# A change to a kernel

A Trainium2 kernel in raw Bass. Each change is traced through the code before it is run; then its result is given, and at the end why.

## The inputs

From the reference program:

~~~python
D_MODEL = 1024
BATCH = 1
SEQ = 128
DEPTH = 1
DEC_BATCH = 1
DEC_SEQ = 1024
PAST_LEN = 128
GRID_W = 64
ML_HEADS = 4
ML_DK = 128
ML_DV = 128
ML_WIDTH = ML_HEADS * ML_DV
HG_HEADS = 4
HG_DK = 128
HG_DV = 128
HG_WIDTH = HG_HEADS * HG_DV
AT_HEADS = 8
AT_KV_HEADS = 2
AT_GROUP = AT_HEADS // AT_KV_HEADS
AT_HD = 64
AT_WIDTH = AT_HEADS * AT_HD
N_BRANCH = 3
BRANCH_W = ML_WIDTH
FFN_HIDDEN = -(-8 * D_MODEL // (3 * 256)) * 256
CHUNK = 64
Q_BLOCK = 128
ROPE_THETA = 10000.0
EPS = 1e-6
IN_SIZES = (ML_HEADS * ML_DK, ML_HEADS * ML_DK, ML_WIDTH, ML_WIDTH, 2 * 2 * ML_HEADS,
            HG_HEADS * HG_DK, 2 * HG_HEADS * HG_DK, HG_WIDTH, HG_WIDTH,
            AT_HEADS * AT_HD, AT_KV_HEADS * AT_HD, AT_KV_HEADS * AT_HD, N_BRANCH * D_MODEL)
IN_COLS = 2 * ML_HEADS * ML_DK + 2 * ML_WIDTH + 4 * ML_HEADS + 3 * HG_HEADS * HG_DK + 2 * HG_WIDTH + (AT_HEADS + 2 * AT_KV_HEADS) * AT_HD + N_BRANCH * D_MODEL
~~~

The reference program's inputs, by name, type and shape:

~~~text
x_prompt: float32 [1, 128, 1024]
x_sample: float32 [1, 1024, 1024]
c: float32 [1, 1024]
cache_k: float32 [1, 1, 128, 2, 64]
cache_v: float32 [1, 1, 128, 2, 64]
state_ml_C: float32 [1, 1, 2, 4, 128, 128]
state_ml_n: float32 [1, 1, 2, 4, 128]
state_ml_m: float32 [1, 1, 2, 4]
state_hg_S: float32 [1, 1, 2, 4, 128, 128]
c_ctx: float32 [1024]
w_ada: float32 [1, 1024, 6144]
b_ada: float32 [1, 6144]
norm1_g: float32 [1, 1024]
norm2_g: float32 [1, 1024]
w_in: float32 [1, 1024, 8464]
ml_gate_b: float32 [1, 2, 2, 4]
ml_norm_g: float32 [1, 512]
hg_lb_logits: float32 [1, 2, 512]
hg_norm_g: float32 [1, 512]
q_norm_g: float32 [1, 64]
k_norm_g: float32 [1, 64]
w_branch: float32 [1, 3, 512, 1024]
w_out: float32 [1, 1024, 1024]
w_ffn_in: float32 [1, 1024, 5632]
w_ffn_out: float32 [1, 2816, 1024]
final_g: float32 [1024]
~~~

## The kernel

This version passes the check below. Parts that the changes do not touch are left out, as marked.

~~~python
from contextlib import ExitStack
import concourse.bass as bass
import numpy as np
from concourse import mybir
F32 = mybir.dt.float32
F32R = mybir.dt.float32r
I32 = mybir.dt.int32
BF16 = mybir.dt.bfloat16
ALU = mybir.AluOpType
ACT = mybir.ActivationFunctionType
AX = mybir.AxisListType
P = 128
D = 1024
KD = D // P
CTX, LAT = 128, 1024
T = CTX + LAT
NT = T // P
TH = T // 3
# ... lines 19 to 24 left out
FFN = 2816
NH = FFN // P
EPS = 1e-6
HALF = 256
UNIT = KD * HALF
NTB = 5
# ... lines 31 to 33 left out
GR = 32 + 4
# ... lines 35 to 37 left out
def three_passes(pe, out, lhs, rhs, first, last):
    for n, (a, b) in enumerate(HL):
        mm = pe.matmul(out, lhs[a], rhs[b], start=first and n == 0, stop=last and n == 2)
    return mm
class Core:
    pass
class Phase:
    def __init__(self, nc, tag):
        self.nc, self.tag, self.stack, self.sems = nc, tag, ExitStack(), []
    def __enter__(self):
        return self
    def __exit__(self, *a):
        self.stack.__exit__(*a)
        self.nc.clear_and_free_semaphores(self.sems)
        self.nc.all_engine_barrier()
    def sb(self, name, shape, dt=F32):
        return self.stack.enter_context(self.nc.sbuf_tensor(f"{self.tag}_{name}", shape, dt))
    def sem(self, name):
        handle = self.nc.alloc_semaphore(f"{self.tag}_{name}")
        self.sems.append(handle)
        return handle
    def block(self):
        return self.stack.enter_context(self.nc.Block())
class Chain:
    def __init__(self, eng, sem):
        self.eng, self.sem, self.n = eng, sem, 0
# ... lines 64 to 79 left out
        mm = pe.matmul(g.ps[r, bank, :], g.sc[:, k, :], w[:, k, :], start=k < 4, stop=k >= KD - 4)
# ... lines 81 to 83 left out
        mm = pe.matmul(cols[:, 8 * b + 2 * t:8 * b + 2 * t + 2], row[:, t * P:t * P + P], g.sel[:], start=True, stop=True)
# ... lines 85 to 87 left out
    bias = g.vcol[:, b0:b0 + 16].unsqueeze(2).broadcast_to([P, 16, 2])
# ... lines 89 to 93 left out
def front(nc, g):
    io, ps = g.io, g.ps
    WL = 2 * P
    WK = WL + 16
    NR = 2
    GROUPS = ((0, 1), (1, 4), (5, 4))
    with Phase(nc, "prj") as ph:
        with nc.sbuf_tensor("prj_xt", [P, NT, D], F32) as xt:
# ... lines 102 to 107 left out
        raw = [ph.sb(f"raw{i}", [P, UNIT]) for i in range(NR)]
        w = [[ph.sb(f"w{n}{i}", [P, KD * 512], F32R) for i in range(2)] for n in ("hi", "lo")]
        stage = ph.sb("tst", [P, 6 * 512])
        tst = [stage[:, 512 * i:512 * i + 512] for i in range(6)]
        junk = stage[:, 1024:2048]
# ... lines 113 to 115 left out
        ss, ms, rstd, half = (ph.sb(n, [P, NT]) for n in ("ss", "ms", "rstd", "half"))
        grow = ph.sb("grow", [98, 512])
        bias, m0 = ph.sb("bias", [GR, 2]), ph.sb("m0", [GR, 1])
# ... lines 119 to 122 left out
        rows_in, pool, squared, rstd_done = ph.sem("rows_in"), ph.sem("pool"), ph.sem("squared"), ph.sem("rstd_done")
        x_in = [ph.sem(f"x_in{i}") for i in range(4)]
# ... lines 125 to 134 left out
        dve, gin, cleared, kept, mg_done = (ph.sem(n) for n in ("dve", "gin", "cleared", "kept", "mg_done"))
# ... lines 136 to 162 left out
        block = ph.block()
        @block.sync
        def _(sp):
            def load(u, src, width):
                if u >= NR:
                    if kinds[u - NR] == "w":
                        sp.wait_ge(lo_done, w_count(u - NR))
                    else:
                        sp.wait_ge(ada_used, a_count(u - NR))
                sp.dma_start(raw[u % NR][:, 0:width], src).then_inc(raw_in[u % NR], 16)
# ... lines 173 to 229 left out
        def _(gp):
            gp.memset(g.ident[:], 0.0).then_inc(pool, 1)
            gp.memset(half[:], -0.5).then_inc(pool, 1)
            gp.wait_ge(pool, 1)
            gp.affine_select(out=g.ident[:], in_=g.ident[:], compare_op=ALU.not_equal, fill=1.0,
                             base=0, pattern=[[-1, P]], channel_multiplier=1).then_inc(ident_done, 1)
            gp.memset(g.sc[:], 0.0).then_inc(sc_clear, 1)
            gp.memset(mg[:], 0.0).then_inc(cleared, 1)
            for n, (t0, nt) in enumerate(GROUPS):
                gp.wait_ge(squared, t0 + nt)
                gp.tensor_scalar(ms[:, t0:t0 + nt], ss[:, t0:t0 + nt], 1.0 / D, EPS, ALU.mult, ALU.add).then_inc(pool, 1)
                gp.wait_ge(pool, 3 + n)
                gp.tensor_tensor(rstd[:, t0:t0 + nt], ms[:, t0:t0 + nt], half[:, t0:t0 + nt], ALU.pow).then_inc(rstd_done, 1)
            gp.wait_ge(turned, 24)
            gp.memset(keep[:], 1.0).then_inc(kept, 1)
            gp.wait_ge(kept, 1)
            gp.memset(keep[0:HEADS, 0:T:P], 0.0).then_inc(kept, 1)
            gp.memset(keep[32:GR, P - 1:T:P], 0.0).then_inc(kept, 1)
# ... lines 248 to 369 left out
            def square(i):
                if i:
                    act.wait_ge(squared, i)
                act.activation(junk, xt[:, i, :], ACT.Square, accum_out=ss[:, i:i + 1]).then_inc(squared, 1)
# ... lines 374 to 571 left out
        self.g, self.first, self.count, self.banks = g, first, count, banks
        self.raw = [ph.sb(f"graw{i}", [P, KD, P]) for i in range(2)]
        self.w = [[ph.sb(f"gw{n}{i}", [P, KD, P], F32R) for i in range(2)] for n in ("hi", "lo")]
# ... lines 575 to 577 left out
        self.hi, self.lo, self.mm, self.ev = (ph.sem(n) for n in ("ghi", "glo", "gmm", "gev"))
        self.at = {"PE": 0, "ACT": 0, "DVE": 0, "SP": 0}
    def _next(self, who, n, most):
        lo = self.at[who]
        self.at[who] = min(lo + n, most)
        return range(lo, self.at[who])
    def load(self, sp, n):
        for j in self._next("SP", n, self.count):
            if j >= 2:
                sp.wait_ge(self.lo, j - 1)
            src = self.g.io["w_bg"][self.first + j].rearrange("p (k n) -> p k n", k=KD)
            sp.dma_start(self.raw[j % 2][:], src).then_inc(self.raw_in[j % 2], 16)
# ... lines 590 to 633 left out
def mlstm(nc, g):
    io, ps = g.io, g.ps
    V1 = DK + 1
    SC, TR, CA, CB, YT, CT = range(6)
    OUT = (4, 0, 4)
    with Phase(nc, "mls") as ph:
# ... lines 640 to 655 left out
        ss, ms, rstd, half = (ph.sb(n, [P, NT]) for n in ("ss", "ms", "rstd", "half"))
# ... lines 657 to 659 left out
        sem = {n: ph.sem(n) for n in ("const", "r6", "wsl", "mol", "mask", "misc", "cols", "dx", "wsx", "qw", "smm", "pw",
                                      "kt", "kw", "cmm", "st", "omm", "dve", "y", "sq", "ss", "ms", "rstd", "yn", "ytm",
                                      "yte", "yout", "cout")}
        gates = Gates(g, ph, 0, 12, (6, 7))
        groups = range(3)
        block = ph.block()
# ... lines 666 to 725 left out
                gp.wait_ge(sem["ms"], h + 1)
                gp.tensor_tensor(rstd[:], ms[:], half[:], ALU.pow).then_inc(sem["rstd"], 1)
# ... lines 728 to 733 left out
                    pe.wait_ge(sem["pw"], 6 * h + 2 * n)
# ... lines 735 to 753 left out
            def out(h, n):
                s = h % 2
                if n == 2:
                    pe.wait_ge(sem["y"], 3 * h + 1)
                for d in range(2):
                    for j in range(3):
                        t = 3 * n + j
                        c = slice(t * P, t * P + P)
                        to = ps[:, OUT[n] + d, j * V1:j * V1 + V1]
                        mm = pe.matmul(to, ub[s][:, d, c], va[s][:, t, :], start=True, stop=t == 0)
                        if t:
                            mm = pe.matmul(to, wsb[:, d, c], st[:, d, t, :], start=False, stop=True)
                    mm.then_inc(sem["omm"], 1)
# ... lines 767 to 787 left out
                pe.wait_ge(sem["pw"], 6 * h + 6)
# ... lines 789 to 839 left out
                        act.wait_ge(sem["ss"], 3 * h + n)
# ... lines 841 to 843 left out
                act.wait_ge(sem["ss"], 3 * h + 3)
                act.activation(ms[:], ss[:], ACT.Copy, bias=EPS, scale=1.0 / DK).then_inc(sem["ms"], 1)
# ... lines 846 to 866 left out
        def _(v):
            link = Chain(v, sem["dve"])
            QS = DK ** -0.5
# ... lines 870 to 877 left out
                                               op0=ALU.mult, op1=ALU.mult).then_inc(sem["pw"], 1)
# ... lines 879 to 934 left out
                        v.wait_ge(sem["ms"], h)
                    v.tensor_reduce(ss[:, three], sq[:], AX.X, ALU.add).then_inc(sem["ss"], 1)
                gates.split(v, 2)
                v.wait_ge(sem["rstd"], h + 1)
# ... lines 939 to 947 left out
def hgrn(nc, g):
    io, ps = g.io, g.ps
    LEVELS = 8
    OUT = (4, 5, 6)
    with Phase(nc, "hgr") as ph:
# ... lines 953 to 964 left out
        ss, ms, rstd, half = (ph.sb(n, [P, NT]) for n in ("ss", "ms", "rstd", "half"))
# ... lines 966 to 968 left out
        sem = {n: ph.sem(n) for n in ("const", "mask", "hfl", "gates", "ini", "lmm", "pc", "upd", "far", "diag", "ktm", "kte",
                                      "smm", "dve", "omm", "sq", "ss", "ms", "rstd", "yn", "ytm", "yte", "yout", "cout", "st")}
        gates = Gates(g, ph, 12, 12, (7,))
        block = ph.block()
# ... lines 973 to 978 left out
            def load(h):
                s = h % 2
                if h >= 2:
                    sp.wait_ge(sem["yout"], 16 * (h - 1))
                tok = lambda c: g.tok_dram[:, h * P + c:h * P + c + P].rearrange("(t p) v -> p t v", p=P)
                for dst, src in ((q[s][:], g.feat_dram[(h + R_HQ) * P:(h + R_HQ) * P + P, :]),
                                 (va[s][:], tok(C_HI)), (hg[s][:], tok(C_HG)),
                                 (s0[s][:, 0, :], io["hg_s0"][0, h * P:h * P + P, :]),
                                 (s0[s][:, 1, :], io["hg_s0"][1, h * P:h * P + P, :]),
                                 (gn[s][:], io["hg_g"][h * P:h * P + P, :])):
                    sp.dma_start(dst, src).then_inc(loaded[s], 16)
# ... lines 990 to 1009 left out
        def _(gp):
            gp.memset(half[:], -0.5).then_inc(sem["const"], 1)
            gp.memset(ad[:], 0.0).then_inc(sem["const"], 1)
            gp.memset(am[:], 0.0).then_inc(sem["const"], 1)
            for h in range(HEADS):
                gp.wait_ge(sem["st"], 6 * h + 6)
                for d in range(2):
                    gp.dma_start(g.outs["hg_s"][d, h * P:h * P + P, :], st[:, d, 0, :]).then_inc(sem["cout"], 16)
                for n in range(3):
                    three = slice(3 * n, 3 * n + 3)
                    gp.wait_ge(sem["ms"], 3 * h + n + 1)
                    gp.tensor_tensor(rstd[:, three], ms[:, three], half[:, three], ALU.pow).then_inc(sem["rstd"], 1)
            gp.wait_ge(sem["cout"], 32 * HEADS)
# ... lines 1023 to 1133 left out
        def _(act):
# ... lines 1135 to 1140 left out
            def work(h):
# ... lines 1142 to 1166 left out
                for n in range(3):
                    for d in range(2):
                        m = 2 * n + d
                        first = 3 * n if d == 0 else 6 - 3 * n
# ... lines 1171 to 1178 left out
                    act.wait_ge(sem["ss"], 3 * h + n + 1)
                    act.activation(ms[:, 3 * n:3 * n + 3], ss[:, 3 * n:3 * n + 3], ACT.Copy, bias=EPS, scale=1.0 / DK
                                   ).then_inc(sem["ms"], 1)
# ... lines 1182 to 1199 left out
        def _(v):
# ... lines 1201 to 1209 left out
            def work(h):
# ... lines 1211 to 1240 left out
                for n in range(3):
                    for d in range(2):
                        m = 2 * n + d
                        first = 3 * n if d == 0 else 6 - 3 * n
# ... lines 1245 to 1271 left out
                        v.wait_ge(sem["ms"], 3 * h - 2 + n)
                    v.tensor_reduce(ss[:, three], sq[:], AX.X, ALU.add).then_inc(sem["ss"], 1)
# ... lines 1274 to 1279 left out
                    v.wait_ge(sem["rstd"], 3 * h + n + 1)
# ... lines 1281 to 1292 left out
def attention(nc, g):
    io, ps = g.io, g.ps
# ... lines 1295 to 1298 left out
    QS = HD ** -0.5
    with Phase(nc, "att") as ph:
# ... lines 1301 to 1304 left out
        kt = [ph.sb(f"kt{n}", [P, KV, NK * P], F32R) for n in ("hi", "lo")]
# ... lines 1306 to 1330 left out
        sem = {n: ph.sem(n) for n in names.split()}
        block = ph.block()
# ... lines 1333 to 1336 left out
        def _(sp):
            tok = lambda c, w: g.tok_dram[:, c:c + w].rearrange("(t p) v -> p t v", p=P)
            with nc.allow_non_contiguous_dma(reason="rows of 64 values"):
                sp.dma_start(kn[:].rearrange("p t h d -> p t (h d)"), tok(C_AK, KV * HD)).then_inc(sem["load"], 16)
# ... lines 1341 to 1364 left out
        def _(gp):
# ... lines 1366 to 1399 left out
        def _(pe):
# ... lines 1401 to 1458 left out
                    pe.wait_ge(sem["on"], n + 1)
# ... lines 1460 to 1465 left out
                pe.wait_ge(sem["on"], 2 * i + 1)
# ... lines 1467 to 1471 left out
            def group(i, kv, more):
# ... lines 1473 to 1511 left out
        def _(act):
# ... lines 1513 to 1528 left out
            for c in range(AH):
                act.activation(prc[:, c * P:c * P + P], ps[:, 4 + c // G, c % G * P:c % G * P + P], ACT.Exp,
                               bias=mxc[:, c:c + 1], scale=QS).then_inc(sem["cex"], 1)
# ... lines 1532 to 1547 left out
            def group(i, kv, more):
                n = 2 * i + kv
                if more:
                    queries(use(i, 0 if kv == 0 else 3), 1 - kv)
                for j in range(NT):
                    act.wait_ge(sem["s2"], 9 * n + j + 1)
                    act.wait_ge(sem["pv"], 9 * n + j + 1)
                    act.activation(pt[j % 3][:], ps[:, ST + j % 3, :], ACT.Exp, scale=QS).then_inc(sem["ex"], 1)
                    if j == 3 and kv == 0:
                        output(use(i, 1), i)
                if more:
                    shifts(use(i, 2 if kv == 0 else 4), 1 - kv)
# ... lines 1560 to 1569 left out
        def _(v):
# ... lines 1571 to 1573 left out
            v.wait_ge(sem["load"], 64)
# ... lines 1575 to 1646 left out
            v.sem_inc(sem["on"], 1)
# ... lines 1648 to 1656 left out
                                ALU.mult).then_inc(sem["on"], 1)
# ... lines 1658 to 1692 left out
def blend(nc, g):
    io, ps = g.io, g.ps
    KB, NB = 4, 3
    with Phase(nc, "mrg") as ph:
        ys = [g.ys0[:], g.zb[:, 0:8 * T].rearrange("p (k t) -> p k t", t=T)]
        raw = [g.wraw[:, 2048 * s:2048 * s + 2048] for s in range(2)]
# ... lines 1699 to 1706 left out
        free = g.merged[:].rearrange("p k t -> p (k t)")
        xin, x1, xs, hm = ([free[:, (2 * n + i) * D:(2 * n + i + 1) * D] for i in range(2)] for n in range(4))
        hm = [x.rearrange("p (k n) -> p k n", k=KD) for x in hm]
        junk = free[:, 8 * D:9 * D]
        ss, ms, rstd = (ph.sb(n, [P, NT]) for n in ("ss", "ms", "rstd"))
        half = ph.sb("half", [P, 1])
        y_in = [ph.sem(f"y_in{k}") for k in range(KB)]
        w_in = [ph.sem(f"w_in{i}") for i in range(2)]
        bg_in = [ph.sem(f"bg_in{i}") for i in range(4)]
        wo_in = [ph.sem(f"wo_in{i}") for i in range(4)]
        x_in = [ph.sem(f"x_in{i}") for i in range(2)]
        x_out = [ph.sem(f"x_out{i}") for i in range(2)]
        y_hi, y_lo, w_hi, w_lo, wo_hi, wo_lo = (ph.sem(n) for n in ("y_hi", "y_lo", "w_hi", "w_lo", "wo_hi", "wo_lo"))
        mm_done, taken, bg_sig, summed, m_hi, m_lo = (ph.sem(n) for n in ("mm_done", "taken", "bg_sig", "summed", "m_hi", "m_lo"))
        dve, g_in, o_mm, gated, x1_done, squared = (ph.sem(n) for n in ("dve", "g_in", "o_mm", "gated", "x1_done", "squared"))
        pool, rstd_done, xs_done, turned = (ph.sem(n) for n in ("pool", "rstd_done", "xs_done", "turned"))
        scaled, h_full, h_hi, h_lo = (ph.sem(n) for n in ("scaled", "h_full", "h_hi", "h_lo"))
        ahead, next_hi = ph.sem("ahead"), ph.sem("next_hi")
        block = ph.block()
        @block.sync
        def _(sp):
# ... lines 1728 to 1755 left out
        def _(gp):
            gp.memset(half[:], -0.5).then_inc(pool, 1)
            for n in range(8 * NB):
                if n >= 4:
                    gp.wait_ge(taken, n - 3)
                gp.dma_start(bg[n % 4], g.bg_dram[n * P:n * P + P, :]).then_inc(bg_in[n % 4], 16)
            for i in range(NT):
                gp.wait_ge(squared, i + 1)
                gp.tensor_scalar(ms[:, i:i + 1], ss[:, i:i + 1], 1.0 / D, EPS, ALU.mult, ALU.add).then_inc(pool, 1)
                gp.wait_ge(pool, i + 2)
                gp.tensor_tensor(rstd[:, i:i + 1], ms[:, i:i + 1], half[:], ALU.pow).then_inc(rstd_done, 1)
        @block.scalar
        def _(act):
            def branch_hi(n, k):
                act.wait_ge(y_in[k], 16 * n)
                act.activation(ys[n % 2][:, k, :], ys[n % 2][:, KB + k, :].bitcast(F32), ACT.Copy).then_inc(y_hi, 1)
            def weight_hi(n, s):
                act.wait_ge(w_in[s], 16 * n)
                act.wait_ge(mm_done, 8 * n + 4 * s - 4)
                act.activation(w[0][s], raw[s], ACT.Copy).then_inc(w_hi, 1)
            def out_hi(k):
                act.wait_ge(wo_in[k % 4], 16 * (k // 4) + 16)
                act.wait_ge(mm_done, 16 if k < 4 else 20 if k < 6 else 24)
                act.activation(wo[k][0], quarter[k % 4], ACT.Copy).then_inc(wo_hi, 1)
            def merged_hi(k):
                act.wait_ge(summed, k + 1)
                act.wait_ge(mm_done, 24)
                act.activation(h[0][:, k, :], g.merged[:, k, :], ACT.Copy).then_inc(m_hi, 1)
# ... lines 1784 to 1805 left out
            def square(i):
                act.wait_ge(x1_done, i + 1)
                act.dma_start(g.x1_dram[i * P:i * P + P, :], x1[i % 2]).then_inc(x_out[i % 2], 16)
                if i:
                    act.wait_ge(squared, i)
                act.activation(junk, x1[i % 2], ACT.Square, accum_out=ss[:, i:i + 1]).then_inc(squared, 1)
                act.wait_ge(rstd_done, i + 1)
                if i >= 2:
                    act.wait_ge(turned, i - 1)
                act.activation(xs[i % 2], x1[i % 2], ACT.Copy, scale=rstd[:, i:i + 1]).then_inc(xs_done, 1)
            def split(i):
                act.wait_ge(h_full, i + 1)
                act.activation(h[0][:, :, i * P:i * P + P], hm[i % 2][:], ACT.Copy).then_inc(h_hi, 1)
# ... lines 1819 to 1824 left out
            act.activation(g.wt[:, 0, :], raw[0], ACT.Copy).then_inc(next_hi, 1)
# ... lines 1826 to 1829 left out
        def _(v):
            link = Chain(v, dve)
            def branch_lo(n, k):
                x = ys[n % 2]
                v.wait_ge(y_hi, KB * (n - 1) + k + 1)
                v.tensor_tensor(x[:, KB + k, :], x[:, KB + k, :].bitcast(F32), x[:, k, :].bitcast(F32), ALU.subtract).then_inc(y_lo, 1)
            def weight_lo(n, s):
                v.wait_ge(w_hi, 2 * (n - 1) + s + 1)
                v.tensor_tensor(w[1][s], raw[s], w[0][s].bitcast(F32), ALU.subtract).then_inc(w_lo, 1)
            def out_lo(k):
                v.wait_ge(wo_hi, k + 1)
                v.tensor_tensor(wo[k][1], quarter[k % 4], wo[k][0].bitcast(F32), ALU.subtract).then_inc(wo_lo, 1)
            def merged_lo(k):
                v.wait_ge(m_hi, k + 1)
                if k == 4:
                    v.wait_ge(summed, KD)
                v.tensor_tensor(h[1][:, k, :], g.merged[:, k, :], h[0][:, k, :].bitcast(F32), ALU.subtract).then_inc(m_lo, 1)
            for n in range(NB):
                for t in range(8):
# ... lines 1849 to 1853 left out
                    into = g.merged[:, t, :]
                    dst = part[t % 2] if n else into
# ... lines 1856 to 1860 left out
                    if n == 2:
                        v.tensor_tensor(into, into, part[t % 2], ALU.add).then_inc(summed, 1)
# ... lines 1863 to 1879 left out
            v.wait_ge(g_in, 32)
            v.wait_ge(m_lo, KD)
            def residual(i):
                who = min(i, 1)
                v.wait_ge(o_mm, i + 1)
                if i >= 2:
                    v.wait_ge(x_out[i % 2], 16 * (i // 2))
                    v.wait_ge(xs_done, i - 1)
                v.tensor_tensor(x1[i % 2].rearrange("p (a n) -> p a n", a=2), ps[:, 2 * (i % 2):2 * (i % 2) + 2, :],
                                g1[:, who, :].rearrange("p (a n) -> p a n", a=2), ALU.mult).then_inc(gated, 1)
                v.wait_ge(gated, i + 1)
                v.wait_ge(x_in[i % 2], 16 * (i // 2) + 16)
                v.tensor_tensor(x1[i % 2], x1[i % 2], xin[i % 2], ALU.add).then_inc(x1_done, 1)
            def modulated(i):
                who = min(i, 1)
# ... lines 1895 to 1902 left out
            def split(i):
                v.wait_ge(h_hi, i + 1)
                v.tensor_tensor(h[1][:, :, i * P:i * P + P], hm[i % 2], h[0][:, :, i * P:i * P + P].bitcast(F32),
                                ALU.subtract).then_inc(h_lo, 1)
# ... lines 1907 to 1918 left out
        def _(pe):
            for m in range(8 * NB):
# ... lines 1921 to 1923 left out
                if n and t % 4 == 0:
                    pe.wait_ge(w_lo, 2 * (n - 1) + s + 1)
                if m >= 2:
                    pe.wait_ge(taken, m - 1)
                ws = [x[s].rearrange("p (k n) -> p k n", k=KB) for x in w]
                for c in range(3):
                    for k in range(KB):
                        mm = three_passes(pe, ps[:, 3 * (t % 2) + c, 0:TH], [x[:, k, t % 4 * P:t % 4 * P + P] for x in ws],
                                          [ys[n % 2][:, KB * b + k, c * TH:(c + 1) * TH] for b in range(2)], k == 0, k == KB - 1)
# ... lines 1933 to 1942 left out
            for i in range(NT):
                if i >= 2:
                    pe.wait_ge(gated, i - 1)
                for k in range(KD):
                    if i == 0:
                        pe.wait_ge(m_lo, k + 1)
                        pe.wait_ge(wo_lo, k + 1)
                    for n in range(2):
                        mm = three_passes(pe, ps[:, 2 * (i % 2) + n, :], [x[:, k, i * P:i * P + P] for x in h],
                                          [x[:, 512 * n:512 * n + 512] for x in wo[k]], k == 0, k == KD - 1)
                mm.then_inc(o_mm, 1)
                if i:
                    turn(i - 1)
            turn(NT - 1)
# ... lines 1957 to 2101 stand in the diff
                            u = 3 * n + (2, 5, 7).index(k)
                            out(j - 1, 1 - s, range(u, u + 1))
            step(0, 0, first=True)
# ... lines 2105 to 2174 stand in the diff
    with ExitStack() as stack:
        g = Core()
        g.io, g.outs = io, outs
        dram = lambda name, shape: nc.dram_tensor(name, shape, F32).ap()
        g.gate_rows = dram("gate_rows", [2, 2 * D])
        g.tok_dram = dram("tok_dram", [T, TW])
        g.feat_dram = dram("feat_dram", [NFQ * HALF, T])
        g.bg_dram = dram("bg_dram", [NBG * HALF, T])
# ... lines 2183 to 2185 left out
        g.x1_dram = dram("x1_dram", [T, D])
        sb = lambda n, s, d=F32: stack.enter_context(nc.sbuf_tensor(n, s, d))
        g.ps = stack.enter_context(nc.psum_tensor("ps", [P, 8, 512], F32))
        g.ident = sb("ident", [P, P])
        g.mod = sb("mod", [P, 4, KD, 2])
# ... lines 2191 to 2194 left out
        def operand(hs, name):
            return [hs.enter_context(nc.sbuf_tensor(f"{name}_{n}", [P, KD, T], F32R)) for n in ("hi", "lo")]
        with ExitStack() as hs:
            with nc.sbuf_tensor("hx", [P, 2 * KD * T], F32) as g.hx:
                pass
            g.h = operand(hs, "h")
            front(nc, g)
            mlstm(nc, g)
            hgrn(nc, g)
# ... lines 2204 to 2211 stand in the diff
            pass
        g.xb = sb("xb", [P, KD, T], F32R)
        with nc.sbuf_tensor("zf", [P, 6 * D + 5 * T], F32) as g.zf:
            pass
        g.zb = sb("zb", [P, 6 * D + 5 * T], F32R)
        blend(nc, g)
# ... lines 2218 to 2224 stand in the diff
                                .reshape(n // width, P, k // P * width))
def lay_out(i):
    w_in = np.asarray(i["w_in"])[0]
    o = {}
    at = {}
    pos = 0
    for name, n in (("mq", 512), ("mk", 512), ("mv", 512), ("mo", 512), ("mg", 16), ("hq", 512), ("hf", 1024),
                    ("hi", 512), ("hg", 512), ("aq", 512), ("ak", 128), ("av", 128), ("bg", 3072)):
        at[name] = w_in[:, pos:pos + n]
        pos += n
    aq = at["aq"].reshape(D, KV, AH // KV, HD).transpose(0, 2, 1, 3).reshape(D, AH * HD)
    tok = np.concatenate([at["mv"], at["mo"], at["hi"], at["hg"], aq], axis=1)
    wt = tok.reshape(2, 4, P, NTB, 512).transpose(3, 0, 2, 1, 4).reshape(2 * NTB, P, UNIT)
    last = np.concatenate([at["ak"], at["av"], at["mg"]], axis=1)
    feat = np.concatenate([at["mq"], at["mk"], at["hq"], at["hf"]], axis=1)
    o["w_tok"] = np.ascontiguousarray(wt)
    o["w_tok_last"] = units(last, TLAST)[0]
    o["w_feat"] = units(feat, HALF)
    o["w_bg"] = units(at["bg"], P)
    wa = np.asarray(i["w_ada"])[0].reshape(D, 6, D)
    wa = np.concatenate([wa[:, 0:2], wa[:, 3:5], wa[:, 2:3], wa[:, 5:6]], axis=1).reshape(D, 6 * D)
# ... lines 2246 to 2289 left out
def kernel(**inputs):
# ... lines 2291 to 2294 left out
    io = {name[3:]: nc.dram_tensor(name, a.shape, mybir.dt.from_np(a.dtype), kind="ExternalInput").ap()
          for name, a in arrays.items()}
    outs = {name: nc.dram_tensor(f"out_{name}", shape, F32, kind="ExternalOutput").ap() for name, shape in OUTS}
    build(nc, io, outs)
    r = run_bass_kernel_spmd(nc, [arrays], core_ids=[0]).results[0]
    y_prompt, y_sample, k, v, ml_s, ml_m, hg_s = (np.asarray(r[f"out_{name}"]) for name, _ in OUTS)
# ... lines 2301 to 2305 left out
~~~

## The check

Each version is built for the chip and then run in the instruction-level simulator with its race detector on. The run must end, and the outputs must be finite and agree with the reference within bounds. A version can fail by a data race, a semaphore race, a deadlock, NaN or inf, wrong values, a read of memory that it has not written, or a refusal by the build. The simulator fills memory that was never written with NaN and refuses most reads of bytes that still belong to an earlier tile.

## Change 1, to the kernel above

~~~diff
--- before.py
+++ after.py
@@ -1957,145 +1957,247 @@
 def ffn(nc, g):
     io, ps = g.io, g.ps
     with Phase(nc, "ffn") as ph:
-        raw = [g.wraw[:, UNIT * i:UNIT * i + UNIT] for i in range(2)]
+        raw, raw1 = g.wraw[:, 0:UNIT], g.wraw[:, UNIT:2 * UNIT]
         w = [[g.wt[:, 2 * n + i, :].rearrange("p (k n) -> p k n", k=KD) for i in range(2)] for n in range(2)]
         ow = [[g.zb[:, (2 * n + i) * D:(2 * n + i + 1) * D] for i in range(2)] for n in range(2)]
-        oraw = [g.zf[:, at:at + D] for at in (5 * D + 5 * T, 4 * D)]
+        oraw, g2 = g.zf[:, 5 * D + 5 * T:6 * D + 5 * T], g.zf[:, 4 * D:5 * D]
         gate = g.zf[:, 5 * D:5 * D + T]
         a = [[g.zb[:, 5 * D + (2 * n + i + 1) * T:5 * D + (2 * n + i + 2) * T] for i in range(2)] for n in range(2)]
-        w_in = [ph.sem(f"w_in{i}") for i in range(2)]
-        o_in = [ph.sem(f"o_in{i}") for i in range(2)]
-        w_hi, w_lo, o_hi, o_lo = (ph.sem(n) for n in ("w_hi", "w_lo", "o_hi", "o_lo"))
-        gu_mm = ph.sem("gu_mm")
-        silu = ph.sem("silu")
-        prod = ph.sem("prod")
-        a_hi, a_lo = ph.sem("a_hi"), ph.sem("a_lo")
-        out_mm = ph.sem("out_mm")
-        added = ph.sem("added")
-        cleared = ph.sem("cleared")
+        pw = [g.wrawr[:, UNIT + n * D:UNIT + n * D + D] for n in range(2)]
+        pw_last = [g.wt[:, 2 * n, 0:D] for n in range(2)]
+        fg, g2p = g.wraw[:, 0:D], g.wraw[:, D:2 * D]
+        xp, junk = g.wtf[:, 0, D:2 * D], g.wtf[:, 2, D:2 * D]
+        ss, rstd = (ph.sb(n, [P, NT]) for n in ("ss", "rstd"))
+        w_in, o_in = ph.sem("w_in"), ph.sem("o_in")
+        w_hi, w_lo, p_hi, p_lo, o_gated, o_hi, o_lo = (ph.sem(n) for n in ("w_hi", "w_lo", "p_hi", "p_lo", "o_gated", "o_hi", "o_lo"))
+        gu_mm, silu, prod, a_hi, a_lo = (ph.sem(n) for n in ("gu_mm", "silu", "prod", "a_hi", "a_lo"))
+        out_mm, added, cleared, x1_in, g2_in, last_in = (ph.sem(n) for n in ("out_mm", "added", "cleared", "x1_in", "g2_in", "last_in"))
+        prompt, squared, rstd_done, y_done, y_out = (ph.sem(n) for n in ("prompt", "squared", "rstd_done", "y_done", "y_out"))
         GATE, UP, OUT = 0, 3, 6
+        L, LS = NH - 1, 1
+        LATE = (0, 3, 1, 4)
         block = ph.block()
         @block.sync
         def _(sp):
-            def load(j, s, wait=True):
-                if wait:
-                    sp.wait_ge(w_lo, j - 1)
-                sp.dma_start(raw[s], io["w_ffn_in"][bass.ds(j, 1)].rearrange("a p n -> (a p) n")).then_inc(w_in[s], 16)
-                if wait:
-                    sp.wait_ge(o_lo, j - 1)
-                sp.dma_start(oraw[s], io["w_ffn_out"][bass.ds(j * P, P), :]).then_inc(o_in[s], 16)
-            for s in range(2):
-                sp.sem_inc(w_in[s], 16)
-            sp.sem_inc(o_in[0], 16)
-            sp.dma_start(oraw[1], io["w_ffn_out"][P:2 * P, :]).then_inc(o_in[1], 16)
-            with sp.Fori(0, NH // 2 - 1) as i:
-                for s in range(2):
-                    load(2 * i + s + 2, s)
+            def load(j):
+                sp.wait_ge(w_lo, j)
+                sp.dma_start(raw, io["w_ffn_in"][bass.ds(j, 1)].rearrange("a p n -> (a p) n")).then_inc(w_in, 16)
+            def load_out(j):
+                sp.wait_ge(o_lo, j)
+                sp.dma_start(oraw, io["w_ffn_out"][bass.ds(j * P, P), :]).then_inc(o_in, 16)
+            sp.sem_inc(w_in, 32)
+            sp.sem_inc(o_in, 16)
+            sp.dma_start(g2, g.gate_rows[1, D:2 * D].partition_broadcast(P)).then_inc(g2_in, 16)
+            for i in range(0, LAT // P, 4):
+                sp.dma_start(g.acc[:, 1 + i:5 + i, :],
+                             g.x1_dram[P + i * P:P + (i + 4) * P, :].rearrange("(t p) d -> p t d", p=P)).then_inc(x1_in, 16)
+            with sp.Fori(0, NH - 2) as i:
+                load(i + 2)
+                load_out(i + 1)
+            sp.wait_ge(o_lo, L)
+            sp.dma_start(oraw, io["w_ffn_out"][L * P:L * P + P, :]).then_inc(o_in, 16)
+            sp.wait_ge(w_lo, NH)
+            sp.dma_start(g2p, g.gate_rows[0, D:2 * D].partition_broadcast(P)).then_inc(last_in, 16)
+            sp.dma_start(xp, g.x1_dram[0:P, :]).then_inc(last_in, 16)
+            sp.dma_start(fg, io["final_g"].partition_broadcast(P)).then_inc(last_in, 16)
+            for i in range(NT):
+                sp.wait_ge(y_done, i + 1)
+                dst = g.outs["y_sample"][i * P - P:i * P, :] if i else g.outs["y_prompt"]
+                sp.dma_start(dst, g.acc[:, i, :]).then_inc(y_out, 16)
+            sp.wait_ge(y_out, 16 * NT)
         @block.gpsimd
         def _(gp):
-            gp.memset(g.acc, 0.0).then_inc(cleared, 1)
-        def times(j, s):
-            return 8 * j + 16 - 8 * s
+            gp.memset(g.acc[:, 0, :], 0.0).then_inc(cleared, 1)
+            for i in range(NT):
+                gp.wait_ge(squared, i + 1)
+                gp.tensor_scalar(rstd[:, i:i + 1], ss[:, i:i + 1], EPS, -0.5, ALU.add, ALU.pow).then_inc(rstd_done, 1)
         @block.scalar
         def _(act):
             act.sem_inc(silu, 3)
-            def w_split(j, s, wait=True):
-                act.wait_ge(w_in[s], times(j, s))
-                if wait:
+            def w_split(j, s, first=False):
+                act.wait_ge(w_in, 16 * j + 16)
+                if not first:
                     act.wait_ge(gu_mm, 6 * j - 6)
-                act.activation(w[0][s].rearrange("p k n -> p (k n)"), raw[s], ACT.Copy).then_inc(w_hi, 1)
-            def step(j, s, first=False, last=False):
-                if not last:
-                    w_split(j + 1, 1 - s, not first)
+                act.activation(w[0][s].rearrange("p k n -> p (k n)"), raw1 if first else raw, ACT.Copy).then_inc(w_hi, 1)
+            def gated(j, t, n, first=False):
+                act.wait_ge(gu_mm, 6 * j + n + 1)
+                if not first:
+                    act.wait_ge(a_lo, 3 * j + t - 2)
+                act.activation(gate[:, t * TH:t * TH + TH], ps[:, GATE + t, 0:TH], ACT.Silu).then_inc(silu, 1)
+            def a_split(j, s, t):
+                act.wait_ge(prod, 3 * j + t + 4)
+                act.activation(a[0][s][:, t * TH:t * TH + TH], gate[:, t * TH:t * TH + TH], ACT.Copy).then_inc(a_hi, 1)
+            def prompt_hi(j, s, into, first=False):
+                act.wait_ge(o_in, 16 * j + 16)
+                if first:
+                    act.wait_ge(w_lo, 2)
+                else:
+                    act.wait_ge(out_mm, 18 * j - 16)
+                act.activation(into, oraw, ACT.Copy).then_inc(p_hi, 1)
+            def out_hi(j, s, first=False):
+                act.wait_ge(o_gated, j + 1)
+                if not first:
+                    act.wait_ge(added, 18 * j - 16)
+                act.activation(ow[0][s], oraw, ACT.Copy).then_inc(o_hi, 1)
+            def step(j, s, first=False):
+                w_split(j + 1, 1 - s, first)
                 for t in range(3):
-                    act.wait_ge(gu_mm, 6 * j + t + 1)
-                    if not first:
-                        act.wait_ge(a_lo, 3 * j + t - 2)
-                    act.activation(gate[:, t * TH:t * TH + TH], ps[:, GATE + t, 0:TH], ACT.Silu).then_inc(silu, 1)
+                    gated(j, t, t, first)
                     if t == 0:
-                        act.wait_ge(o_in[s], times(j, s))
-                        if not first:
-                            act.wait_ge(added, 18 * j - 16)
-                        act.activation(ow[0][s], oraw[s], ACT.Copy).then_inc(o_hi, 1)
+                        prompt_hi(j, s, pw[0], first)
+                    if t == 1:
+                        out_hi(j, s, first)
                 for t in range(3):
-                    act.wait_ge(prod, 3 * j + t + 4)
-                    act.activation(a[0][s][:, t * TH:t * TH + TH], gate[:, t * TH:t * TH + TH], ACT.Copy).then_inc(a_hi, 1)
+                    a_split(j, s, t)
             act.sem_inc(w_hi, 1)
             step(0, 0, first=True)
             with act.Fori(0, NH // 2 - 1) as i:
                 for s in range(2):
                     step(2 * i + 1 + s, 1 - s)
-            step(NH - 1, 1, last=True)
+            act.wait_ge(gu_mm, 6 * L)
+            act.wait_ge(o_in, 16 * NH)
+            act.activation(pw_last[0], oraw, ACT.Copy).then_inc(p_hi, 1)
+            out_hi(L, LS)
+            for t in range(3):
+                gated(L, t, 2 * t)
+                a_split(L, LS, t)
+            for i in range(NT):
+                if i:
+                    act.wait_ge(added, 18 * L + 2 * i + 4)
+                    act.wait_ge(squared, i)
+                else:
+                    act.wait_ge(prompt, 4)
+                act.activation(junk, g.acc[:, i, :], ACT.Square, scale=1.0 / 32.0, accum_out=ss[:, i:i + 1]).then_inc(squared, 1)
         @block.vector
         def _(v):
             v.sem_inc(prod, 3)
             v.sem_inc(added, 2)
-            def w_split(j, s):
+            def w_split(j, s, first=False):
                 v.wait_ge(w_hi, j + 1)
-                v.tensor_tensor(w[1][s].rearrange("p k n -> p (k n)"), raw[s],
+                v.tensor_tensor(w[1][s].rearrange("p k n -> p (k n)"), raw1 if first else raw,
                                 w[0][s].rearrange("p k n -> p (k n)").bitcast(F32), ALU.subtract).then_inc(w_lo, 1)
-            def add(j, us):
+            def add(n, u, bank):
+                dst = g.acc[:, u // 2, u % 2 * 512:u % 2 * 512 + 512]
+                v.wait_ge(out_mm, n + u + 1)
+                v.tensor_tensor(dst, dst, ps[:, bank, :], ALU.add).then_inc(added, 1)
+            def adds(j, us):
                 for u in us:
-                    dst = g.acc[:, u // 2, u % 2 * 512:u % 2 * 512 + 512]
-                    v.wait_ge(out_mm, 18 * j + u + 1)
-                    v.tensor_tensor(dst, dst, ps[:, OUT + u % 2, :], ALU.add).then_inc(added, 1)
-            def times_up(j, t):
+                    add(18 * j, u, OUT + u % 2)
+            def prompt_lo(j, s, hi, lo):
+                v.wait_ge(p_hi, j + 1)
+                v.tensor_tensor(lo, oraw, hi.bitcast(F32), ALU.subtract).then_inc(p_lo, 1)
+                v.wait_ge(p_lo, j + 1)
+                v.tensor_tensor(oraw, oraw, g2, ALU.mult).then_inc(o_gated, 1)
+            def out_lo(j, s):
+                v.wait_ge(o_hi, j + 1)
+                v.tensor_tensor(ow[1][s], oraw, ow[0][s].bitcast(F32), ALU.subtract).then_inc(o_lo, 1)
+            def times_up(j, t, n):
                 r = slice(t * TH, t * TH + TH)
-                v.wait_ge(gu_mm, 6 * j + t + 4)
+                v.wait_ge(gu_mm, 6 * j + n + 1)
                 v.wait_ge(silu, 3 * j + t + 4)
                 v.tensor_tensor(gate[:, r], gate[:, r], ps[:, UP + t, 0:TH], ALU.mult).then_inc(prod, 1)
             def a_split(j, s, t):
                 r = slice(t * TH, t * TH + TH)
                 v.wait_ge(a_hi, 3 * j + t + 1)
                 v.tensor_tensor(a[1][s][:, r], gate[:, r], a[0][s][:, r].bitcast(F32), ALU.subtract).then_inc(a_lo, 1)
-            def step(j, s, first=False, last=False):
+            def step(j, s, first=False):
                 if not first:
-                    add(j - 1, range(0, 3))
-                if not last:
-                    w_split(j + 1, 1 - s)
+                    adds(j - 1, range(0, 3))
+                w_split(j + 1, 1 - s, first)
                 if not first:
-                    add(j - 1, range(3, 6))
-                v.wait_ge(o_hi, j + 1)
-                v.tensor_tensor(ow[1][s], oraw[s], ow[0][s].bitcast(F32), ALU.subtract).then_inc(o_lo, 1)
+                    adds(j - 1, range(3, 6))
+                prompt_lo(j, s, pw[0], pw[1])
                 if not first:
-                    add(j - 1, range(6, 9))
+                    adds(j - 1, range(6, 9))
+                out_lo(j, s)
                 for t in range(3):
                     u = 9 + 3 * t
                     if not first:
-                        add(j - 1, range(u, u + 2))
-                    times_up(j, t)
+                        adds(j - 1, range(u, u + 2))
+                    times_up(j, t, 3 + t)
                     if not first:
-                        add(j - 1, range(u + 2, u + 3))
+                        adds(j - 1, range(u + 2, u + 3))
                     a_split(j, s, t)
             v.sem_inc(w_lo, 1)
+            v.wait_ge(g2_in, 16)
+            step(0, 0, first=True)
             v.wait_ge(cleared, 1)
-            step(0, 0, first=True)
+            v.wait_ge(x1_in, 32)
             with v.Fori(0, NH // 2 - 1) as i:
                 for s in range(2):
                     step(2 * i + 1 + s, 1 - s)
-            step(NH - 1, 1, last=True)
-            add(NH - 1, range(18))
+            def last_add(u):
+                add(18 * L, u, OUT + u % 2 if u < 9 else LATE[(u - 9) % 4])
+            def residual():
+                v.wait_ge(last_in, 48)
+                v.wait_ge(added, 18 * L + 4)
+                v.tensor_tensor(g.acc[:, 0, :], g.acc[:, 0, :], g2p, ALU.mult).then_inc(prompt, 2)
+                v.wait_ge(prompt, 2)
+                v.tensor_tensor(g.acc[:, 0, :], g.acc[:, 0, :], xp, ALU.add).then_inc(prompt, 2)
+            def norm(i):
+                v.wait_ge(rstd_done, i + 1)
+                v.scalar_tensor_tensor(out=g.acc[:, i, :], in0=g.acc[:, i, :], scalar=rstd[:, i:i + 1], in1=fg,
+                                       op0=ALU.mult, op1=ALU.mult).then_inc(y_done, 1)
+            prompt_lo(L, LS, pw_last[0], pw_last[1])
+            out_lo(L, LS)
+            times_up(L, 0, 1)
+            a_split(L, LS, 0)
+            last_add(0)
+            last_add(1)
+            residual()
+            last_add(2)
+            times_up(L, 1, 3)
+            a_split(L, LS, 1)
+            last_add(3)
+            last_add(4)
+            norm(0)
+            last_add(5)
+            last_add(6)
+            last_add(7)
+            norm(1)
+            last_add(8)
+            times_up(L, 2, 5)
+            a_split(L, LS, 2)
+            last_add(9)
+            norm(2)
+            last_add(10)
+            last_add(11)
+            norm(3)
+            last_add(12)
+            last_add(13)
+            norm(4)
+            last_add(14)
+            last_add(15)
+            norm(5)
+            last_add(16)
+            last_add(17)
+            for i in (6, 7, 8):
+                norm(i)
         @block.tensor
         def _(pe):
             def out(j, s, us):
                 for u in us:
                     tile = u // 2
                     if u == 0:
+                        pe.wait_ge(p_lo, j + 1)
+                    if u == 2:
                         pe.wait_ge(o_lo, j + 1)
                     if u % 6 == 0:
                         pe.wait_ge(a_lo, 3 * j + u // 6 + 1)
                     pe.wait_ge(added, 18 * j + u + 1)
+                    ws = [pw[0], pw[1]] if u < 2 else [x[s] for x in ow]
                     three_passes(pe, ps[:, OUT + u % 2, :], [x[s][:, tile * P:tile * P + P] for x in a],
-                                 [x[s][:, u % 2 * 512:u % 2 * 512 + 512] for x in ow], True, True).then_inc(out_mm, 1)
+                                 [x[:, u % 2 * 512:u % 2 * 512 + 512] for x in ws], True, True).then_inc(out_mm, 1)
+            def group(j, s, up, t, k):
+                return three_passes(pe, ps[:, (UP if up else GATE) + t, 0:TH], [x[s][:, k, up * P:up * P + P] for x in w],
+                                    [x[:, k, t * TH:t * TH + TH] for x in g.h], k == 0, k == KD - 1)
             def step(j, s, first=False):
                 pe.wait_ge(w_lo, j + 1)
                 for n in range(6):
                     t = n % 3
                     pe.wait_ge(silu if n < 3 else prod, 3 * j + t + 1)
                     for k in range(KD):
-                        mm = three_passes(pe, ps[:, (GATE if n < 3 else UP) + t, 0:TH],
-                                          [x[s][:, k, n // 3 * P:n // 3 * P + P] for x in w],
-                                          [x[:, k, t * TH:t * TH + TH] for x in g.h], k == 0, k == KD - 1)
+                        mm = group(j, s, n // 3, t, k)
                         if k == KD - 1:
                             mm.then_inc(gu_mm, 1)
                         if k in (2, 5, 7) and not first:
@@ -2105,70 +2207,38 @@
             with pe.Fori(0, NH // 2 - 1) as i:
                 for s in range(2):
                     step(2 * i + 1 + s, 1 - s)
-            step(NH - 1, 1)
-            out(NH - 1, 1, range(18))
-def finish(nc, g):
-    io = g.io
-    with Phase(nc, "fin") as ph:
-        x1 = g.yf
-        free = g.xf[:].rearrange("p k t -> p (k t)")
-        g2, fg = free[:, 0:2 * D].rearrange("p (a n) -> p a n", a=2), free[:, 2 * D:3 * D]
-        out = [free[:, (3 + i) * D:(4 + i) * D] for i in range(3)]
-        junk = free[:, 6 * D:7 * D]
-        ss, ms, rstd = (ph.sb(n, [P, NT]) for n in ("ss", "ms", "rstd"))
-        half = ph.sb("half", [P, 1])
-        g_in, x_in, y_out = ph.sem("g_in"), [ph.sem(f"x_in{i}") for i in range(3)], ph.sem("y_out")
-        gated, summed, squared, pool, rstd_done, y_done = (ph.sem(n) for n in ("gated", "summed", "squared", "pool",
-                                                                             "rstd_done", "y_done"))
-        y_outs = [ph.sem(f"y_out{i}") for i in range(3)]
-        block = ph.block()
-        @block.sync
-        def _(sp):
-            for who in range(2):
-                sp.dma_start(g2[:, who, :], g.gate_rows[who, D:2 * D].partition_broadcast(P)).then_inc(g_in, 16)
-            for n in range(3):
-                sp.dma_start(x1[:, 3 * n:3 * n + 3, :],
-                             g.x1_dram[3 * n * P:3 * (n + 1) * P, :].rearrange("(t p) d -> p t d", p=P)).then_inc(x_in[n], 16)
-            sp.dma_start(fg, io["final_g"].partition_broadcast(P)).then_inc(g_in, 16)
-            for i in range(NT):
-                sp.wait_ge(y_done, i + 1)
-                dst = g.outs["y_sample"][i * P - P:i * P, :] if i else g.outs["y_prompt"]
-                sp.dma_start(dst, out[i % 3]).then_inc(y_outs[i % 3], 16)
-            for s in y_outs:
-                sp.wait_ge(s, 48)
-        @block.gpsimd
-        def _(gp):
-            gp.memset(half[:], -0.5).then_inc(pool, 1)
-            for i in range(NT):
-                gp.wait_ge(squared, i + 1)
-                gp.tensor_scalar(ms[:, i:i + 1], ss[:, i:i + 1], 1.0 / D, EPS, ALU.mult, ALU.add).then_inc(pool, 1)
-                gp.wait_ge(pool, i + 2)
-                gp.tensor_tensor(rstd[:, i:i + 1], ms[:, i:i + 1], half[:], ALU.pow).then_inc(rstd_done, 1)
-        @block.scalar
-        def _(act):
-            for i in range(NT):
-                act.wait_ge(summed, i + 1)
-                if i:
-                    act.wait_ge(squared, i)
-                act.activation(junk, x1[:, i, :], ACT.Square, accum_out=ss[:, i:i + 1]).then_inc(squared, 1)
-        @block.vector
-        def _(v):
-            def total(i):
-                v.tensor_tensor(g.acc[:, i, :], g.acc[:, i, :], g2[:, min(i, 1), :], ALU.mult).then_inc(gated, 1)
-                v.wait_ge(x_in[i // 3], 16)
-                v.wait_ge(gated, i + 1)
-                v.tensor_tensor(x1[:, i, :], x1[:, i, :], g.acc[:, i, :], ALU.add).then_inc(summed, 1)
-            v.wait_ge(g_in, 48)
-            total(0)
-            total(1)
-            for i in range(NT):
-                if i + 2 < NT:
-                    total(i + 2)
-                v.wait_ge(rstd_done, i + 1)
-                if i >= 3:
-                    v.wait_ge(y_outs[i % 3], 16 * (i // 3))
-                v.scalar_tensor_tensor(out=out[i % 3], in0=x1[:, i, :], scalar=rstd[:, i:i + 1], in1=fg,
-                                       op0=ALU.mult, op1=ALU.mult).then_inc(y_done, 1)
+            def last_out(u):
+                tile, n = u // 2, slice(u % 2 * 512, u % 2 * 512 + 512)
+                if u == 0:
+                    pe.wait_ge(p_lo, NH)
+                    pe.wait_ge(o_lo, NH)
+                if u % 6 == 0:
+                    pe.wait_ge(a_lo, 3 * L + u // 6 + 1)
+                if u < 9:
+                    bank = OUT + u % 2
+                    pe.wait_ge(added, 18 * L + u + 1)
+                else:
+                    bank = LATE[(u - 9) % 4]
+                    if u >= 13:
+                        pe.wait_ge(added, 18 * L + u - 1)
+                for j in (L - 1, L):
+                    s = j % 2
+                    ws = [x[s] for x in ow] if u >= 2 else pw if j < L else pw_last
+                    mm = three_passes(pe, ps[:, bank, :], [x[s][:, tile * P:tile * P + P] for x in a],
+                                      [x[:, n] for x in ws], j < L, j == L)
+                mm.then_inc(out_mm, 1)
+            pe.wait_ge(w_lo, NH)
+            for n in range(6):
+                up, t = n % 2, n // 2
+                pe.wait_ge(prod if up else silu, 3 * L + t + 1)
+                for k in range(KD):
+                    mm = group(L, LS, up, t, k)
+                    if k == KD - 1:
+                        mm.then_inc(gu_mm, 1)
+                    if n >= 3 and k in (2, 5, 7):
+                        last_out(3 * (n - 3) + (2, 5, 7).index(k))
+            for u in range(9, 18):
+                last_out(u)
 OUTS = [("y_prompt", [CTX, D]), ("y_sample", [LAT, D]), ("k", [CTX, KV * HD]), ("v", [CTX, KV * HD]),
         ("ml_s", [2, HEADS * P, DK + 1]), ("ml_m", [HEADS, 2]), ("hg_s", [2, HEADS * P, DK])]
 def build(nc, io, outs):
@@ -2204,8 +2274,12 @@
         with nc.sbuf_tensor("yf", [P, NT, D], F32) as g.yf:
             pass
         g.ys0 = sb("ys0", [P, KD, T], F32R)
+        with nc.sbuf_tensor("wtf", [P, 4, UNIT], F32) as g.wtf:
+            pass
         g.wt = sb("wt", [P, 4, UNIT], F32R)
-        g.wraw = sb("wraw", [P, 2 * UNIT])
+        with nc.sbuf_tensor("wraw", [P, 2 * UNIT], F32) as g.wraw:
+            pass
+        g.wrawr = sb("wrawr", [P, 2 * UNIT], F32R)
         attention(nc, g)
         g.merged = sb("merged", [P, KD, T])
         with nc.sbuf_tensor("xf", [P, KD, T], F32) as g.xf:
@@ -2218,7 +2292,6 @@
         g.h = [g.ys0, g.xb]
         g.acc = g.merged[:].rearrange("p k t -> p (k t)").rearrange("p (t d) -> p t d", d=D)
         ffn(nc, g)
-        finish(nc, g)
 def units(a, width):
     k, n = a.shape
     return np.ascontiguousarray(a.reshape(k // P, P, n // width, width).transpose(2, 1, 0, 3)
~~~

### Trace

1. The hunks in diff order.
   - Header: `raw`, `raw1` are the halves of `wraw`; there is one `oraw`; `g2` is in `zf`; `pw` is in `wrawr`; `pw_last`, `xp` and `junk` are in `wt`/`wtf`; `w_in` and `o_in` become single semaphores.
   - SP: loads of `g2`, `x1` into `acc`, weights, then `g2p`, `xp`, `fg`, and the output stores.
   - GpSimd: clears tile 0 of `acc` and computes `rstd`.
   - ACT: adds `prompt_hi`, a special last step and the squares.
   - DVE: adds `prompt_lo`, gating, `last_add`, `residual` and `norm`.
   - PE: `pw` for u < 2, then a last step with `last_out` accumulating j=20 and j=21 in banks 6, 7 and 0, 3, 1, 4.
   - `finish` is removed, and `wt` and `wraw` gain aliases of the other dtype.

2. Aliases. `wtf` is opened and closed before `wt`, with the same shape and byte size; `wraw` and `wrawr` are arranged the same way. This adds no lasting bytes. UNIT = 8*256 = 2048 = 2D, so `pw` covers words 2048..4095 of `wraw`, exactly `raw1`. Is `raw1` still being read when `pw` is written? `prompt_hi(0)` has `act.wait_ge(w_lo, 2)`. `w_lo` starts at 1 and reaches 2 when DVE has finished reading `raw1` for j=1. That closes it.

3. Weight loads. `sp.sem_inc(w_in, 32)` covers j=0 and j=1. The loop runs i=0..19 and loads j=2..21. Load 2 waits `w_lo` 2 and ACT waits `w_in` 48 for it. Load 21 waits `w_lo` 21, and ACT waits 352 = 32 + 20*16. Each load waits for the previous one's consumer, so two loads never share the count in flight. `o_in` works alike: j=0 is credited, j=1..20 come from the loop, and j=21 follows `o_lo` 21. The `g2` load is a single DMA with its own semaphore. Both `x1` loads are awaited by the full 32, and all three final loads by the full 48. The Trainium skill's DMA page says only the full count shows landing, and these waits use totals.

4. Down-projection trips. At j=0, ACT copies `oraw` to `pw[0]`, DVE subtracts into `pw[1]`, waits `p_lo` 1, multiplies `oraw` by `g2`, and increments `o_gated`. ACT copies that to `ow[0][0]`, and DVE then forms `ow[1][0]` and raises `o_lo` to 1. At j=10, `prompt_hi` waits `out_mm` 164 = 18*9+2, so u=0 and u=1 of j=9 have finished with `pw`. That closes reuse of `pw`.

5. Initialisation of `acc`. Tile 0 is cleared by GpSimd and tiles 1..8 are loaded from `x1_dram`. DVE waits `cleared` 1 and `x1_in` 32 before its loop, and the first add comes in step 1. These are ordered.

6. Final loads against the last users of their bytes. The printed lines are:
   `sp.wait_ge(o_lo, L)`
   `sp.wait_ge(w_lo, NH)`
   `sp.dma_start(xp, g.x1_dram[0:P, :])`
   with `xp = g.wtf[:, 0, D:2 * D]`. `g2p` writes `wraw` words 1024..2047 and `fg` words 0..1023. Their last readers as `raw` are the splits for j=21, and DVE's split raises `w_lo` to 22. Those two loads are safe.

7. Is slot 0 of `wt` free when `xp` lands there? `w[0][0]` is `wt[:, 0, :]`, viewed as k by 256, so words 1024..2047 are k=4..7. The loop calls `step(2 * i + 1 + s, 1 - s)`. For i=9, s=1 this is step(20, 0), so PE reads `wt[:, 0, :]` throughout j=20.
   `w_lo` gets 1 from `sem_inc` and one each from splits 1..21, reaching 22. Split 21 occurs inside DVE step 20, and its ACT half waits only `gu_mm` 6*21-6 = 120, the end of PE step 19. So `w_lo` 22 says nothing about the end of PE step 20.

8. Does `o_lo` 21 close that gap? `out_lo(20)` follows `adds(19, 6..8)`, whose last wait is `out_mm` 342+8+1 = 351. PE raises that at n=2, k=7 of step 20, through u = 3*2+2 = 8. Groups n=3, 4 and 5 remain. Each calls `group(20, 0, 1, t, k)` and reads `wt[:, 0]` at k=4..7, columns 128..255. ACT's part is `out_hi(20)`, after `gated(20, 1, 1)`, which needs only `gu_mm` 122. No SP wait reaches `gu_mm` 126.
   The DMA into `wtf[:, 0, D:2D]` and the PE reads of the same bytes are therefore unordered. `pw_last[0]` itself is guarded by `act.wait_ge(gu_mm, 6 * L)`; `xp` has nothing equivalent. This is a data race, and it lies inside step 20.

9. Counts in the last step. `adds` runs for j=0..19, so `added` is 2 + 360 = 362 and `out_mm` is 360 after PE step 20. `last_out(0)` has `pe.wait_ge(added, 18 * L + u + 1)`, which is 379. `last_add(0)` waits `out_mm` 378+0+1 = 379. Could another increment supply the missing counts? `out` and `adds` for j=20 are folded into the last pass, and no printed increment replaces their 18. PE waits on `added`, DVE on `out_mm`, and both stay short. `out_hi(L)` waits `added` 362, which is met, so it is not the blocker. The run cannot end: a second fault, later than the first.

10. Remaining waits. `a_lo` is 63 after j=20, matching 3*L, and `gu_mm` is 126, matching 6*L. `prompt` is incremented by 2 on DVE instructions. The Trainium skill's overview lists compute increments as 1, but it does not say that the build refuses 2. GpSimd's `tensor_scalar` with `ALU.pow` and an immediate touches only SBUF tensors; the Trainium skill does not say it is refused. `junk` in slot 2 is written after `prompt` 4, which lies behind the blocked adds.

11. Weighing. Two faults follow from printed lines. The hang is certain on every schedule, but it begins only at `last_out(0)` in step 21. The missing order between the `xp` DMA and PE's reads of `wt[:, 0, D:2D]` also holds on every schedule, and both accesses are reached one step earlier, in step 20. With the race detector on, the forecast is that the race is reported first. The chief doubt is that the hang is reported instead.

Verdict before the run: it fails with a data race (chance of passing: 2 in 100).

### Result

The version was refused by the build.

~~~text
AssertionError: tensor_scalar on nc.gpsimd: op0=add and op1=pow must each be one of bypass, add, subtract, mult, max, min, is_equal, is_gt, is_ge, is_le, is_lt, the Pool engine's TENSOR_SCALAR op set (neuron-cc: NCC_IXCG966 "Instruction engine check failed (Pool)"; a bit-vector op pair is a Vector-engine-only form there, NCC_IBIR766). not_equal and the bit-vector ops run on nc.vector.tensor_scalar; divide, pow, mod and abs_max on neither engine's tensor_scalar
  line 2371, in kernel: build(nc, io, outs)
  line 2294, in build: ffn(nc, g)
  line 2008, in ffn: @block.gpsimd
  line 2013, in _: gp.tensor_scalar(rstd[:, i:i + 1], ss[:, i:i + 1], EPS, -0.5, ALU.add, ALU.pow).then_inc(rstd_done, 1)
~~~

## Trying a fix

The refusal names op0=add, op1=pow on `nc.gpsimd`'s `tensor_scalar`; only the new `rstd` line pairs them, and printed GpSimd code elsewhere raises powers with `tensor_tensor`. A repair needs an allowed add, a wait, then that power. Steps 7 to 9 give two more faults: `xp` needs `gu_mm` 126, and the last pass must count from 360, since only j=0..19 were counted. A third is a cycle: DVE's `norm(0)` needs `square(0)`, which ACT starts after `a_split(L, LS, 2)`; that waits `prod` 69 from `times_up(L, 2, 5)`, later in DVE order. Both early norms must follow that split. The Trainium skill's overview gives compute increments as 1, so `prompt` counts by 1.

~~~diff
--- before.py
+++ after.py
@@ -1968,5 +1968,6 @@
         fg, g2p = g.wraw[:, 0:D], g.wraw[:, D:2 * D]
         xp, junk = g.wtf[:, 0, D:2 * D], g.wtf[:, 2, D:2 * D]
-        ss, rstd = (ph.sb(n, [P, NT]) for n in ("ss", "rstd"))
+        ss, ms, rstd = (ph.sb(n, [P, NT]) for n in ("ss", "ms", "rstd"))
+        half, pool = ph.sb("half", [P, 1]), ph.sem("pool")
         w_in, o_in = ph.sem("w_in"), ph.sem("o_in")
         w_hi, w_lo, p_hi, p_lo, o_gated, o_hi, o_lo = (ph.sem(n) for n in ("w_hi", "w_lo", "p_hi", "p_lo", "o_gated", "o_hi", "o_lo"))
@@ -1999,4 +2000,5 @@
             sp.wait_ge(w_lo, NH)
             sp.dma_start(g2p, g.gate_rows[0, D:2 * D].partition_broadcast(P)).then_inc(last_in, 16)
+            sp.wait_ge(gu_mm, 6 * L)
             sp.dma_start(xp, g.x1_dram[0:P, :]).then_inc(last_in, 16)
             sp.dma_start(fg, io["final_g"].partition_broadcast(P)).then_inc(last_in, 16)
@@ -2009,7 +2011,10 @@
         def _(gp):
             gp.memset(g.acc[:, 0, :], 0.0).then_inc(cleared, 1)
+            gp.memset(half[:], -0.5).then_inc(pool, 1)
             for i in range(NT):
                 gp.wait_ge(squared, i + 1)
-                gp.tensor_scalar(rstd[:, i:i + 1], ss[:, i:i + 1], EPS, -0.5, ALU.add, ALU.pow).then_inc(rstd_done, 1)
+                gp.tensor_scalar(ms[:, i:i + 1], ss[:, i:i + 1], 1.0, EPS, ALU.mult, ALU.add).then_inc(pool, 1)
+                gp.wait_ge(pool, i + 2)
+                gp.tensor_tensor(rstd[:, i:i + 1], ms[:, i:i + 1], half[:], ALU.pow).then_inc(rstd_done, 1)
         @block.scalar
         def _(act):
@@ -2064,8 +2069,8 @@
             for i in range(NT):
                 if i:
-                    act.wait_ge(added, 18 * L + 2 * i + 4)
+                    act.wait_ge(added, 18 * (L - 1) + 2 * i + 4)
                     act.wait_ge(squared, i)
                 else:
-                    act.wait_ge(prompt, 4)
+                    act.wait_ge(prompt, 2)
                 act.activation(junk, g.acc[:, i, :], ACT.Square, scale=1.0 / 32.0, accum_out=ss[:, i:i + 1]).then_inc(squared, 1)
         @block.vector
@@ -2128,11 +2133,11 @@
                     step(2 * i + 1 + s, 1 - s)
             def last_add(u):
-                add(18 * L, u, OUT + u % 2 if u < 9 else LATE[(u - 9) % 4])
+                add(18 * (L - 1), u, OUT + u % 2 if u < 9 else LATE[(u - 9) % 4])
             def residual():
                 v.wait_ge(last_in, 48)
-                v.wait_ge(added, 18 * L + 4)
-                v.tensor_tensor(g.acc[:, 0, :], g.acc[:, 0, :], g2p, ALU.mult).then_inc(prompt, 2)
-                v.wait_ge(prompt, 2)
-                v.tensor_tensor(g.acc[:, 0, :], g.acc[:, 0, :], xp, ALU.add).then_inc(prompt, 2)
+                v.wait_ge(added, 18 * (L - 1) + 4)
+                v.tensor_tensor(g.acc[:, 0, :], g.acc[:, 0, :], g2p, ALU.mult).then_inc(prompt, 1)
+                v.wait_ge(prompt, 1)
+                v.tensor_tensor(g.acc[:, 0, :], g.acc[:, 0, :], xp, ALU.add).then_inc(prompt, 1)
             def norm(i):
                 v.wait_ge(rstd_done, i + 1)
@@ -2151,12 +2156,12 @@
             last_add(3)
             last_add(4)
-            norm(0)
             last_add(5)
             last_add(6)
             last_add(7)
-            norm(1)
             last_add(8)
             times_up(L, 2, 5)
             a_split(L, LS, 2)
+            norm(0)
+            norm(1)
             last_add(9)
             norm(2)
@@ -2217,9 +2222,9 @@
                 if u < 9:
                     bank = OUT + u % 2
-                    pe.wait_ge(added, 18 * L + u + 1)
+                    pe.wait_ge(added, 18 * (L - 1) + u + 1)
                 else:
                     bank = LATE[(u - 9) % 4]
                     if u >= 13:
-                        pe.wait_ge(added, 18 * L + u - 1)
+                        pe.wait_ge(added, 18 * (L - 1) + u - 1)
                 for j in (L - 1, L):
                     s = j % 2
~~~

GpSimd then uses only forms that `blend` already builds, and `ms` and `half` fit because `blend` holds the same four small tensors beside the same large ones. `added` starts the last pass at 362 and ends at 380, matching every wait; `gu_mm` 126 precedes the `xp` load, and no norm stands before the last activation split. The remaining risk is a race through an alias or a left-out line of `blend` that the refusal hid. A pass is the likelier result. Chance of passing: 80 in 100.

The patched version passed the check.

The pass confirms that the build accepts the split power and that the patched version ends with right values and no race in the simulator; it was not run on a chip. The patch cures the fault for the check. It gives up the fused power, the place of two early norms, and the freedom of `fg`, whose load now also waits for `gu_mm`. No run tested the added waits, counts or moves alone, and none shows that `prompt` had to count by 1.

## Why change 1 failed

The set of operations that `tensor_scalar` takes on the Pool engine decides the case, and the source of that rule is the message. The build applies it while it traces the block, before any wait is simulated. Before the change, `finish` kept within it: it formed the mean plus epsilon with multiply and add, and left the power to `tensor_tensor` with `half`.

Three faults stood behind the refusal, by the code. A load into bytes that PE reads must wait for the end of those reads, and `w_lo` and `o_lo` do not give it. A count must start from the increments that were made: the 18 units of j=20 are folded into the last pass. Two engines that wait on each other must issue the work in compatible order: ACT put every square behind its third `a_split`, while DVE put two norms ahead of the product which that split needs.

On a chip. The build refuses this version, so no program exists and nothing reaches a chip.

The trace in hindsight. Step 10 passed over the deciding line. It checked the memory of the operands, but did not check `ALU.pow` against the operations that this engine's `tensor_scalar` takes. The printed code gave the warning: the removed `finish` used `ALU.mult, ALU.add` in `tensor_scalar` and took the power in a separate `tensor_tensor`, as `front` and `blend` do.

Steps 7 and 8 found the unordered `xp` load, and step 9 a count too high by 18. The refusal kept both from being run, and the code bears them out. Step 11 weighed only the race against the hang and left out a refusal by the build, so its forecast that the race is reported first was false. The patched version adds `sp.wait_ge(gu_mm, 6 * L)` and uses `18 * (L - 1)`.

No step of the trace visited the cycle between ACT's squares and DVE's early norms. The patched version moves `norm(0)` and `norm(1)` behind `a_split(L, LS, 2)` on DVE.

To carry over. When a change fuses two instructions into one `tensor_scalar`, check each ALU operation against what that engine's `tensor_scalar` accepts. A `pow` that the passing code issues only through `tensor_tensor` is a sign to stop there.
